# A change to a kernel

A Trainium2 kernel in raw Bass. Each change is traced through the code before it is run; then its result is given, and at the end why.

## The inputs

From the reference program:

~~~python
D_MODEL = 2048
BATCH = 1
SEQ = 256
DEPTH = 1
CHUNK = 64
RET_WIDTH = D_MODEL // 2
RET_HEADS = 8
RET_HEAD_DIM = RET_WIDTH // RET_HEADS
SSM_WIDTH = D_MODEL - RET_WIDTH
SSM_GROUP = 16
SSM_GROUPS = SSM_WIDTH // SSM_GROUP
SSM_STATE = 64
D_FF = -(-8 * D_MODEL // (3 * 256)) * 256
IN_WIDTH = 4 * RET_WIDTH + SSM_WIDTH
ROPE_BASE = 10000.0
EPS = 1e-6
kernel_name = "hybrid_retention_s5_block"
_drawn_inputs = setup_inputs
def setup_inputs(seed: int = 0) -> dict:
    key = jax.random.key(seed)
    ks = jax.random.split(key, 24)
    f32 = jnp.float32
    L = DEPTH
    def nrm(k, shape, scale):
        return jax.random.normal(k, shape, f32) * scale
    def gain(k, shape):
        return 1.0 + 0.02 * jax.random.normal(k, shape, f32)
    n = jnp.arange(SSM_STATE, dtype=f32)
    return {
        "x": nrm(ks[0], (BATCH, SEQ, D_MODEL), 1.0),
        "norm_mix_g": gain(ks[1], (L, D_MODEL)),
        "w_in": nrm(ks[2], (L, D_MODEL, IN_WIDTH), D_MODEL ** -0.5),
        "ret_gn_g": gain(ks[3], (L, RET_WIDTH)),
        "ssm_a_re": -0.5 + 0.01 * nrm(ks[4], (L, SSM_GROUPS, SSM_STATE), 1.0),
        "ssm_a_im": math.pi * n + 0.01 * nrm(ks[5], (L, SSM_GROUPS, SSM_STATE), 1.0),
        "ssm_log_dt": jax.random.uniform(ks[6], (L, SSM_GROUPS), f32, math.log(1e-3), math.log(1e-1)),
        "ssm_b_re": nrm(ks[7], (L, SSM_GROUPS, SSM_STATE, SSM_GROUP), (2 * SSM_GROUP) ** -0.5),
        "ssm_b_im": nrm(ks[8], (L, SSM_GROUPS, SSM_STATE, SSM_GROUP), (2 * SSM_GROUP) ** -0.5),
        "ssm_c_re": nrm(ks[9], (L, SSM_GROUPS, SSM_GROUP, SSM_STATE), (2 * SSM_STATE) ** -0.5),
        "ssm_c_im": nrm(ks[10], (L, SSM_GROUPS, SSM_GROUP, SSM_STATE), (2 * SSM_STATE) ** -0.5),
        "ssm_d": nrm(ks[11], (L, SSM_WIDTH), 1.0),
        "ssm_w_glu": nrm(ks[12], (L, SSM_WIDTH, SSM_WIDTH), SSM_WIDTH ** -0.5),
        "ssm_b_glu": nrm(ks[13], (L, SSM_WIDTH), 0.01),
        "ssm_out_g": gain(ks[14], (L, SSM_WIDTH)),
        "w_out": nrm(ks[15], (L, D_MODEL, D_MODEL), D_MODEL ** -0.5),
        "norm_ffn_g": gain(ks[16], (L, D_MODEL)),
        "w_gate": nrm(ks[17], (L, D_MODEL, D_FF), D_MODEL ** -0.5),
        "w_up": nrm(ks[18], (L, D_MODEL, D_FF), D_MODEL ** -0.5),
        "w_down": nrm(ks[19], (L, D_FF, D_MODEL), D_FF ** -0.5),
        "norm_final_g": gain(ks[20], (D_MODEL,)),
    }
def setup_inputs(seed=0):
    import zlib
    import numpy as np
    out = dict(_drawn_inputs(seed))
    spreads = {}
    factors = {'norm_mix_g': 2.801,
     'ret_gn_g': 54.652,
     'ssm_a_re': 200.0,
     'ssm_b_glu': 45.616,
     'ssm_out_g': 100.96,
     'norm_ffn_g': 18.974,
     'norm_final_g': 23.685,
     'ssm_a_im': 44.008,
     'ssm_log_dt': 45.848,
     'ssm_b_re': 61.48,
     'ssm_b_im': 60.192,
     'ssm_c_re': 60.696,
     'ssm_c_im': 61.384}
    for name, (base, spread) in spreads.items():
        noise = np.random.default_rng([zlib.crc32(name.encode()), seed]).standard_normal(out[name].shape)
        drawn = base * np.exp(spread * noise) if base else spread * noise
        out[name] = __import__('jax').numpy.asarray(drawn.astype(out[name].dtype))
    for name, factor in factors.items():
        out[name] = (out[name] * factor).astype(out[name].dtype)
    return out
~~~

## The kernel

This version passes the check below. Parts that the changes do not touch are left out, as marked.

~~~python
from contextlib import ExitStack
import numpy as np
import concourse.bass as bass
from concourse import mybir
P = 128
D_MODEL = 2048
SEQ = 256
TOK = SEQ // P
CHUNK = 64
HEADS = 8
HEAD_DIM = 128
RET_W = D_MODEL // 2
GROUPS, STATE, CH = 64, 64, 16
D_FF = -(-8 * D_MODEL // (3 * 256)) * 256
IN_W = 5 * RET_W
KB = D_MODEL // P
NCOL = 512
# ... lines 18 to 22 left out
RAW = 4
SPL = 4
CK = 2 * NCOL
GRP = KB // 2
# ... lines 27 to 33 left out
FFN0 = SSM0 + N_OUT
FG = D_FF // NCOL
# ... lines 36 to 42 stand in the diff
B_P2, B_P3, B_P4, B_P5, B_P1, B_P6, B_P7 = range(7)
COMBO_AT = tuple(FFN0 + 3 + 3 * c for c in range(4))
RING = 6
# ... lines 46 to 51 left out
VEC_COLS = 128
# ... lines 53 to 92 left out
GLU_ORDER = ((0, 0), (1, 0), (0, 1), (1, 1), (2, 0), (2, 1), (3, 0), (3, 1))
# ... lines 94 to 98 left out
COLS_MOVED = 3
PAIRS = [(a, b) for a in range(4) for b in range(4)]
# ... lines 101 to 108 left out
def build(nc, A, out):
# ... lines 110 to 121 left out
    def sem(name):
        return ctx.enter_context(nc.semaphore(name))
    with ctx:
# ... lines 125 to 127 left out
        actA_hi = sb("actA_hi", [P, 8, SEQ], F32R)
        actA_lo = sb("actA_lo", [P, 8, SEQ], F32R)
# ... lines 130 to 136 stand in the diff
                    [("state", [P, GROUPS, NCH], F32), ("swapped", [P, GROUPS, NCH], F32)],
                    [("below_kT", [P, GROUPS, NCH], F32), ("kT", [P, HEADS, SEQ], F32)],
                    [("warm", [P, NCOL], F32)])
        x2, state, swapped, kT, warm = (m[k] for k in ("x2", "state", "swapped", "kT", "warm"))
        m = overlay([("qT", [P, HEADS, SEQ], F32)], [("ff_turned", [P, 4, TOK, 4, 32], F32), ("ff_moved", [P, TOK, 4, 4, 32], F32)], [("u_tok", [P, TOK, 1024], F32)],
# ... lines 142 to 144 left out
        ff_turned, ff_moved = m["ff_turned"], m["ff_moved"]
# ... lines 146 to 149 left out
        s_mixed = [[m["sA_hi"][:, i] for i in range(2)], [m["sA_lo"][:, i] for i in range(2)]]
# ... lines 151 to 161 left out
        v, sg, uT, x_tok, g_final, mix_lo = (m[k] for k in ("v", "sg", "uT", "x_tok", "g_final", "mix_lo"))
        cos, sin, y1 = (cosA, m["cosB"]), (sinA, m["sinB"]), m["y1"]
        m = overlay(
# ... lines 165 to 168 left out
             ("wb1", [P, BG, LOC, CH], F32), ("wb2", [P, BG, LOC, CH], F32)],
            [("x_in", [P, X_IN], F32)],
# ... lines 171 to 179 stand in the diff
        vec = x_in[:, 0:N_VEC]
        par = x_in[:, PAR_COL:PAR_COL + 3 * GROUPS].rearrange("p (a g) -> p a g", a=3)
        wb = [m[k] for k in ("wb0", "wb1", "wb2")]
        y1T_parts = ((y1A_hi, y1A_lo), (y1B_hi, y1B_lo))
        m = overlay(
            [("b_im", [P, GROUPS, CH], F32), ("above_b_im", [P, 2, GROUPS, CH], F32), ("b_re", [P, GROUPS + 1, CH], F32),
# ... lines 186 to 194 stand in the diff
        sb("to_128", [P, 16])
# ... lines 196 to 199 left out
            [("sB_hi", [P, 2, 4, P], F32R), ("sB_lo", [P, 2, 4, P], F32R)],
# ... lines 201 to 206 stand in the diff
                    [("raw_more", [P, 2, CK], F32)])
# ... lines 208 to 226 left out
        ps = ctx.enter_context(nc.psum_tensor("ps", [P, 8, NCOL], F32))
# ... lines 228 to 230 left out
        d_raw = [sem(f"d_raw{i}") for i in range(RING)]
        d_xT = [sem(f"d_xT{i}") for i in range(KB // 2)]
        d_uTst = [sem(f"d_uTst{i}") for i in range(2)]
        d_u = [sem(f"d_u{i}") for i in range(2)]
        d_xtok = [sem(f"d_xtok{i}") for i in range(TOK)]
        d_b, d_c = sem("d_b"), sem("d_c")
        d_swap_back = [sem(f"d_swap_back{i}") for i in range(2)]
        d_dec = [sem(f"d_dec{i}") for i in range(2)]
        d_ktab = [sem(f"d_ktab{i}") for i in range(TBUF)]
        d_kst = [sem(f"d_kst{i}") for i in range(2)]
        d_rope, d_dsk, d_ident, d_xres, d_gfin, d_out = (sem(n) for n in (
            "d_rope", "d_dsk", "d_ident", "d_xres", "d_gfin", "d_out"))
        names = (
            "first_high high_done low_done pe_done xh_ready xl_ready proj_free dve_step pool_step angles_ready turn_step decays_ready scanned state_ready "
            "const_ready warm_ready table_ready c_ready ss_ready rstd_mix_ready rstd_ssm_ready rstd_ffn_ready rstd_fin_ready dt_ready trig_in_ready "
# ... lines 246 to 258 stand in the diff
        def x_cols(kb):
            first = VEC_COLS + SEQ * kb + (3 * GROUPS if kb >= 2 else 0)
            return slice(first, first + SEQ)
        def in_col(n):
            return IN_COLS[n // GRP]
        def chunk_source(n):
# ... lines 265 to 267 left out
            elif n < RET0:
                pair, half_ = GLU_ORDER[n - GLU0]
# ... lines 270 to 285 left out
        def h2_column(c, part):
            if c < 2:
                return (actA_hi, actA_lo)[part][:, 4 * c:4 * c + 4]
            return (h2B_hi, h2B_lo)[part][:, 4 * c - 8:4 * c - 4]
        def count(turn, each, n):
            return n if turn is None else turn * each + n
        def mixed_at(c):
# ... lines 293 to 301 stand in the diff
            return (actB_hi, actB_lo)[part][:, kb - 8, :]
# ... lines 303 to 310 left out
        def landed(c, turn=None):
            before = 16 * (LOOP0 // RAW) if c % RING < RAW else 0
# ... lines 313 to 330 left out
        def move(eng, pairs, turned, moved, landed):
            for a, b in pairs:
                eng.dma_start(moved[32 * b:32 * b + 32, :, a].rearrange("p t k j -> p t (k j)"),
                              turned[32 * a:32 * a + 32, b].rearrange("p t k j -> p t (k j)")).then_inc(landed, 16)
        @block.sync
        def _(sp):
# ... lines 337 to 348 left out
            def before(n):
# ... lines 350 to 389 left out
            def down(j, c):
                col, k = divmod(c - 2 * GRP, 2)
# ... lines 392 to 398 left out
            def turn(j, last=False):
                for c in range(RING, TURN + RING):
                    sp.wait_ge(S["low_done"], j * TURN + (LOOP0 + c - RING + 1))
                    if c < TURN:
                        refill(c, gate_up(j, c) if c < 2 * GRP else down(j, c))
                    elif last:
                        refill(c, down(j + 1, c - TURN + 2 * GRP))
                    else:
                        refill(c, gate_up(j + 1, c - TURN))
                    if last and c == TURN + RING - 4:
                        sp.wait_ge(S["turned"], COLS_MOVED + FG)
                        move(sp, PAIRS[0:8], ff_turned, ff_moved, d_last)
# ... lines 411 to 413 left out
            sp.wait_ge(S["mix_free"], 1 + NM * (FG - 1))
# ... lines 415 to 423 left out
        def _(act):
            def high(n):
                act.wait_ge(d_raw[n % RAW], 16 * (n // RAW + 1))
                if n >= SPL:
                    act.wait_ge(S["pe_done"], n - SPL + 1)
                if n == 0:
                    nc.scalar.activation(w_hi[:, 0, 0:NCOL], raw[:, 0, 0:NCOL], ACT.Copy).then_inc(S["first_high"], 1)
                    nc.scalar.activation(w_hi[:, 0, NCOL:], raw[:, 0, NCOL:], ACT.Copy).then_inc(S["high_done"], 1)
                    return
                nc.scalar.activation(w_hi[:, n % SPL], raw[:, n % RAW], ACT.Copy).then_inc(S["high_done"], 1)
            def loop_high(c, turn=None, at=slice(0, CK)):
                act.wait_ge(*landed(c, turn))
                act.wait_ge(S["pe_done"], count(turn, TURN, LOOP0 + c - SPL + 1))
                nc.scalar.activation(w_hi[:, c % SPL, at], raw_of(c)[:, at], ACT.Copy).then_inc(S["high_done"], 1)
            def mix_high(c, turn=None):
                q = mixed_at(c)
# ... lines 440 to 447 stand in the diff
                    loop_high(c + 1, turn, slice(NCOL, CK))
                    mix_high(c, turn)
                else:
# ... lines 451 to 459 stand in the diff
                    nc.scalar.activation(act_block(kb, 0), x_in[:, x_cols(kb)], ACT.Copy, scale=vec[:, V_MIX + kb:V_MIX + kb + 1]
# ... lines 461 to 463 left out
            nc.scalar.activation(half[:, 0:1], warm[:, 0:1], ACT.Copy).then_inc(S["table_ready"], 1)
            def ret_out(p):
                act.wait_ge(S["head_mm"], 2 * p + 2)
                nc.scalar.activation(ret[:, 2 * p:2 * p + 2].rearrange("p h s -> p (h s)"), ps[:, 7],
                                     ACT.Copy).then_inc(S["out_free"], 1)
# ... lines 469 to 490 left out
            def side(n):
# ... lines 492 to 511 left out
                if 0 <= evac < len(IN_COLS):
# ... lines 513 to 517 left out
                    for t in range(TOK):
                        src = ps[:, 2 * (gi % 2) + t]
                        scale = rstd[:, R_MIX, t:t + 1]
                        half_ = (c % 2) * NCOL
# ... lines 522 to 541 left out
                for b in range(NB):
# ... lines 543 to 563 left out
                    if n == V_AT[b] + 4:
# ... lines 565 to 567 left out
                        sums = ps[:, 7, 0:2 * P].rearrange("p (a s) -> p a s", a=2)
# ... lines 569 to 627 left out
            def y1T_out(r):
                h, part = divmod(r, 2)
# ... lines 630 to 637 left out
            def glu_pair(p):
                act.wait_ge(S["pe_done"], GLU0 + GLU_END[p])
# ... lines 640 to 643 left out
            def glu_half(q):
                act.wait_ge(S["zT_ready"], q + 1)
                nc.scalar.activation(sqT[:, 4 * q:4 * q + 4], zT[:, 4 * q:4 * q + 4], ACT.Square
                                     ).then_inc(S["sqT_ready"], 1)
                for c in range(4):
                    c8 = 4 * q + c
                    nc.scalar.activation(actB_hi[:, c8], zT[:, c8], ACT.Copy,
                                         scale=vec[:, V_OUTG + c8:V_OUTG + c8 + 1]).then_inc(S["ssm_hi"], 1)
# ... lines 652 to 658 left out
            def h2_high(c):
# ... lines 660 to 662 left out
                else:
                    act.wait_ge(S["h2_mm"], c + 1 - COLS_MOVED)
                for k in range(4):
                    kb = 4 * c + k
# ... lines 667 to 673 stand in the diff
                    nc.scalar.activation(sqT[:, 0:2].rearrange("p a s -> p (a s)"),
                                         x2[:, t, NCOL * c:NCOL * (c + 1)], ACT.Square,
                                         accum_out=ss4[:, 0, c, t:t + 1]).then_inc(S["x2_sq"], 1)
# ... lines 677 to 685 left out
            def silu_first():
                act.wait_ge(S["pe_done"], FFN0 + GRP)
                for t in range(TOK):
                    nc.scalar.activation(ff_act[:, t], ps[:, t], ACT.Silu, scale=rstd[:, R_FFN, t:t + 1]
                                         ).then_inc(S["silu_ready"], 1)
            def first_product(j):
                act.wait_ge(S["mix_free"], j * NM + (NM + 1))
                act.wait_ge(S["mix_low"], j * NM + NM)
                nc.scalar.activation(mix[:, 0], ps[:, B_P1], ACT.Copy).then_inc(S["p1_ready"], 1)
            def silu(j):
                act.wait_ge(S["turned"], j + (COLS_MOVED + 1))
                act.wait_ge(S["sum_step"], j * 4 + 4)
# ... lines 698 to 703 stand in the diff
                                     ).then_inc(S["ffT_hi_ready"], 1)
            act.wait_ge(S["rstd_ffn_ready"], 1)
            silu_first()
            for n in range(FFN0 + GRP + 4, LOOP0):
                high(n)
                for c in range(4):
                    if n == COMBO_AT[c] + 2:
# ... lines 711 to 723 stand in the diff
                        silu(j)
                    if c == GRP + SPL + 3:
                        ffT_high(j + 1)
                    if last and c == 2 * GRP + 9:
                        act.wait_ge(d_last, MOVED // 2)
# ... lines 729 to 735 stand in the diff
                loop_high(TURN + c, FG - 2)
            for i, (t, at) in enumerate(LAST_ORDER):
                act.wait_ge(S["last_added"], i + 1)
# ... lines 739 to 752 left out
        def _(dve):
# ... lines 754 to 763 left out
            def loop_low(c, turn=None, at=slice(0, CK)):
                dve.wait_ge(S["high_done"], count(turn, TURN, LOOP0 + c + 1))
                tt(w_lo[:, c % SPL, at], raw_of(c)[:, at], w_hi[:, c % SPL, at].bitcast(F32), ALU.subtract
                   ).then_inc(S["low_done"], 1)
# ... lines 768 to 964 left out
            def y1_low(q):
                dve.wait_ge(S["y1T_hi_ready"], q + 1)
                hi, lo = y1T_parts[q]
                tt(lo[:], y1T[:, 4 * q:4 * q + 4], hi[:].bitcast(F32), ALU.subtract).then_inc(S["y1T_lo_ready"], 1)
            def glu_half(q):
                dve.wait_ge(S["sig_ready"], 4 * q + 4)
                at = slice(4 * q, 4 * q + 4)
                tt(zT[:, at], zT[:, at], y1T[:, at], ALU.mult).then_inc(S["zT_ready"], 1)
                dve.wait_ge(S["ssm_hi"], 4 * q + 4)
                dve.wait_ge(S["zT_ready"], q + 1)
                for c in range(4 * q, 4 * q + 4):
                    gain_low(actB_lo[:, c], zT[:, c], V_OUTG + c, actB_hi[:, c]).then_inc(S["ssm_lo"], 1)
# ... lines 977 to 982 left out
            def h2_low(c):
                for k in range(4):
                    kb = 4 * c + k
                    if k % 2 == 0:
                        dve.wait_ge(S["h2_hi"], kb + 2)
                    gain_low(col_block(h2(kb, 1), c), turned_col(c, k), V_FFN + kb, col_block(h2(kb, 0), c)
                             ).then_inc(S["h2_lo"], 1)
            def out_col_ret(c):
                if c == 0:
                    dve.wait_ge(d_xres, 16)
# ... lines 993 to 1008 stand in the diff
                for t in range(TOK):
                    last = stt(ff_act[:, t], ps[:, 4 + t], rstd[:, R_FFN, t:t + 1], ff_act[:, t], ALU.mult, ALU.mult)
                last.then_inc(S["ff_ready"], 1)
            def ff(count):
                dve.wait_ge(S["silu_ready"], count * 2)
                for t in range(TOK):
                    last = stt(ff_act[:, t], mix[:, 2 * t + 1], rstd[:, R_FFN, t:t + 1], ff_act[:, t], ALU.mult, ALU.mult)
                last.then_inc(S["ff_ready"], 1)
            def h_column(c):
# ... lines 1018 to 1042 stand in the diff
                dve.wait_ge(*landed(c + 1, turn))
                if c % TURN // 2 != MIXED[0]:
                    dve.wait_ge(S["mix_low"], count(turn, NM, q))
                elif turn is not None:
                    dve.wait_ge(S["ff_ready"], turn + 2)
                blocks = raw_pairs[c // 2 % (RING // 2)].rearrange("p s (b n) -> p (s b) n", b=2)
                b11, b21, b12 = (blocks[:, i] for i in range(3))
                tt(mix[:, 0:2], b12.unsqueeze(1).to_broadcast([P, 2, NCOL]), blocks[:, 0::3], ALU.subtract
                   ).then_inc(S["mix_step"], 1)
                dve.wait_ge(S["mix_step"], count(turn, 3 * NM, 3 * q + 1))
                tt(mix[:, 2], b11, mix[:, 1], ALU.subtract).then_inc(S["mix_step"], 1)
                dve.wait_ge(S["mix_step"], count(turn, 3 * NM, 3 * q + 2))
                tt(mix[:, 3], b21, mix[:, 2], ALU.subtract).then_inc(S["mix_step"], 1)
# ... lines 1056 to 1062 stand in the diff
                dve.wait_ge(S["sum_step"], j * 4 + 1)
                tt(mix[:, 2], ps[:, B_P7], mix[:, 1], ALU.add).then_inc(S["sum_step"], 1)
            def last_sums(j):
                dve.wait_ge(S["pe_done"], j * TURN + (LOOP0 + 2 * GRP))
                dve.wait_ge(S["sum_step"], j * 4 + 2)
                tt(mix[:, 1::2], mix[:, 1:3], ps[:, B_P5].unsqueeze(1).to_broadcast([P, 2, NCOL]), ALU.add
                   ).then_inc(S["sum_step"], 1)
                dve.wait_ge(S["sum_step"], j * 4 + 3)
                tt(mix[:, 0:3], ps[:, B_P2:B_P4 + 1], mix[:, 0:3], ALU.add).then_inc(S["sum_step"], 1)
            def turn_blocks(count, moved):
                dve.wait_ge(S["ff_ready"], count)
                if moved is not None:
                    dve.wait_ge(d_moved, moved)
                else:
                    dve.wait_ge(d_cols[2], MOVED // 2)
# ... lines 1078 to 1084 stand in the diff
                    dve.wait_ge(d_cols[c - 2], MOVED // 2)
                    dve.wait_ge(d_cols_pool[c - 2], MOVED // 2)
                turned_blocks(col_turned[c % 2], x2[:, :, NCOL * c:NCOL * (c + 1)])
            def turned_blocks(to, x):
                for t in range(TOK):
                    last = nc.vector.transpose(to[:, :, t].rearrange("p b k j -> p k b j"),
                                               x[:, t].rearrange("p (k b j) -> p k b j", k=4, b=4))
                last.then_inc(S["turned"], 1)
            def ffT_low(count):
# ... lines 1094 to 1105 stand in the diff
                if n == 6:
                    angles()
# ... lines 1108 to 1149 left out
                if n == RET0 + SQUARES_AT:
                    dve.wait_ge(S["sqT_ready"], 2)
                    for k in (4, 2):
                        if k < 4:
                            dve.wait_ge(S["sq_added"], 1)
                        tt(sqT[:, 0:k], sqT[:, 0:k], sqT[:, k:2 * k], ALU.add).then_inc(S["sq_added"], 1)
                if n == RET0 + SQUARES_AT + 5:
                    dve.wait_ge(S["ssq_mm"], 1)
                    ts(ss[:, R_SSM], ps[:, 4, 0:TOK], 1 / RET_W, EPS, ALU.mult, ALU.add).then_inc(S["ssq_ready"], 1)
# ... lines 1159 to 1184 left out
            def pair_low(c, turn=None):
                loop_low(c, turn)
                if mixed_pair(c):
                    loop_low(c + 1, turn, slice(NCOL, CK))
                    mix_low(c, turn)
                else:
                    loop_low(c + 1, turn)
            pair_low(0)
            mix_sums(2)
# ... lines 1194 to 1201 stand in the diff
                        mix_sums(c, j)
                    pair_low(c, j)
                d = 2 * GRP
                loop_low(d, j)
                ffT_low(j + 1)
                loop_low(d + 1, j)
                first_sums(j)
                last_sums(j)
# ... lines 1210 to 1242 stand in the diff
            turn(FG - 2, last=True)
# ... lines 1244 to 1250 stand in the diff
            def gain_col(col):
                at = slice(NCOL * col, NCOL * (col + 1))
                dve.wait_ge(S["last_added"], 2 * col + 2)
                tt(x_gain[:, :, at], x2[:, :, at], g_final[:, at].unsqueeze(1).to_broadcast([P, TOK, NCOL]),
                   ALU.mult).then_inc(S["gain_done"], 1)
            def add_part(i):
# ... lines 1257 to 1263 stand in the diff
                t, at = LAST_ORDER[i]
                dve.wait_ge(S["last_added"], i + 1)
                tt(x_gain[:, t, at], x2[:, t, at], g_final[:, at], ALU.mult).then_inc(S["gain_done"], 1)
# ... lines 1267 to 1297 left out
        def _(pool):
# ... lines 1299 to 1374 left out
            pool.wait_ge(S["ssq_ready"], 1)
            rsqrt(rstd[:, R_SSM], ss[:, R_SSM], S["rstd_ssm_ready"])
            for c in range(COLS_MOVED):
                pool.wait_ge(S["turned"], c + 1)
                if c == 2:
                    pool.wait_ge(S["h2_lo"], 4)
                move(pool, PAIRS[8:], col_turned[c % 2], col_moved[c % 2], d_cols_pool[c])
            for c in range(1, 4):
                pool.wait_ge(S["x2_sq"], 2 * c + 2)
                link(tt(ss4[:, 0, 0], ss4[:, 0, 0], ss4[:, 0, c], ALU.add))
            link(ts(ss[:, R_FFN], ss4[:, 0, 0], 1 / D_MODEL, EPS, ALU.mult, ALU.add))
            rsqrt(rstd[:, R_FFN], ss[:, R_FFN], S["rstd_ffn_ready"])
# ... lines 1387 to 1395 stand in the diff
            mean = ss[:, R_FIN]
            link(tt(mean, ss4[:, 1, 0], ss4[:, 1, 1], ALU.add))
            link(ts(mean, mean, 1.0, EPS, ALU.mult, ALU.add))
            for t in range(TOK):
                one = slice(t, t + 1)
# ... lines 1401 to 1411 left out
        def _(pe):
# ... lines 1413 to 1417 left out
            def column_chunk(n, s, blocks, banks, first, last, frees=None):
                parts = [(k, t, slice(NCOL * k, NCOL * (k + 1)), slice(P * t, P * (t + 1))) for k in range(2) for t in range(TOK)]
# ... lines 1420 to 1426 left out
                ins.then_inc(S["pe_done"], 1)
            def chunk_by_kinds(n, blocks, banks, first, last):
                s = n % SPL
                parts = [(k, t, slice(NCOL * k, NCOL * (k + 1)), slice(P * t, P * (t + 1))) for k in range(2) for t in range(TOK)]
# ... lines 1431 to 1461 left out
            def plain_unit(u, s, fresh, done):
                (a11, a12), (a21, a22) = tokens(u, 0), tokens(u, 1)
                s3, s5 = ([s_plain[part][PLAIN.index(u)][:, i] for part in range(2)] for i in range(2))
                hi, lo = w_blocks(w_hi, s), w_blocks(w_lo, s)
# ... lines 1466 to 1471 left out
            def mixed_unit(u, s, q, turn, fresh, done):
# ... lines 1473 to 1479 left out
                hi, lo = ([x[:, q % 2, b] for b in range(4)] for x in (mix_hi, mix_lo))
# ... lines 1481 to 1587 left out
            def y_batch(b):
# ... lines 1589 to 1596 left out
                for a in range(2):
                    first = y_half(b).start + P * a
# ... lines 1599 to 1607 left out
            def y1_transposes(r):
                h, part = divmod(r, 2)
# ... lines 1610 to 1631 left out
            def channel_squares():
                pe.wait_ge(S["const_ready"], 1)
                pe.wait_ge(S["sq_added"], 2)
                pe.wait_ge(S["ret_lo"], 4)
                for t in range(TOK):
                    for k in range(2):
# ... lines 1638 to 1644 stand in the diff
                        at = (k % 2) * SEQ + t * P
                        col = P * (4 * c + k)
                        ins = tr(ps[:, 4 + 2 * (c % 2) + k // 2, at:at + P], x2[:, t, col:col + P], ident[:])
                ins.then_inc(S["h2_mm"], 1)
            def ff_transposes(count, bank=4):
                pe.wait_ge(S["ff_ready"], count)
# ... lines 1651 to 1699 left out
            for n in range(GLU0, RET0):
                pair, half_ = GLU_ORDER[n - GLU0]
                if half_ == 0:
                    if pair < 2:
                        pe.wait_ge(S["proj_free"], 18 + 2 * pair)
                    else:
                        pe.wait_ge(S["sig_ready"], 2 * (pair - 1))
                pe.wait_ge(S["y1T_lo_ready"], 1 + half_)
                ready(n)
                for k in range(4):
                    hi, lo = (x[:, k] for x in y1T_parts[half_])
                    for j in range(2):
                        at = slice(SEQ * k + P * j, SEQ * k + P * (j + 1))
                        o = ps[:, 2 * (pair % 2) + j, 0:SEQ]
                        first, last = half_ == 0 and k == 0, half_ == 1 and k == 3
                        mm(o, w_hi[:, n % SPL, at], hi, start=first, stop=False)
                        mm(o, w_hi[:, n % SPL, at], lo, start=False, stop=False)
                        ins = mm(o, w_lo[:, n % SPL, at], hi, start=False, stop=last)
                ins.then_inc(S["pe_done"], 1)
                side(n)
            for n in range(RET0, FFN0):
# ... lines 1721 to 1727 stand in the diff
                    pe.wait_ge(S["ret_lo"], 2 * i + 2)
                if part == 1 and c == 0 and i == 0:
                    pe.wait_ge(S["ssm_lo"], 8)
                ready(n)
                column_chunk(n, n % SPL, act_pair(8 * part + 2 * i), 2 * (c % 2), i == 0, i == 3)
                side(n)
# ... lines 1734 to 1742 stand in the diff
                column_chunk(n, n % SPL, h2_pair(2 * i), 4 * up, i == 0, i == GRP - 1,
                             frees="mix_free" if n == LOOP0 - 1 else None)
                side(n)
            def turn(j):
                shared, own = {B_P2, B_P3, B_P4, B_P5}, {B_P1, B_P6, B_P7}
                for u in range(GRP):
                    c = 2 * u
                    fresh = (shared if u == 0 else set()) | (own if u == MIXED[0] else set())
                    done = (shared if u == GRP - 1 else set()) | (own if u == MIXED[-1] else set())
                    if u == 0:
# ... lines 1753 to 1759 stand in the diff
                    else:
                        plain_unit(u, (LOOP0 + c) % SPL, fresh, done)
                for c in range(2 * GRP, TURN):
                    col, k = divmod(c - 2 * GRP, 2)
                    if c == 2 * GRP:
                        pe.wait_ge(S["ffT_lo_ready"], j + 1)
# ... lines 1766 to 1772 stand in the diff
            turn(FG - 2)
# ... lines 1774 to 1780 stand in the diff
                column_chunk(None, i % SPL, ff_pair(ffE_hi, ffE_lo, 2 * k), 6 - 2 * (col % 2), k == 0, k == 1)
            for i, (t, cols) in enumerate(LAST_ORDER[4:]):
                tok = slice(P * t, P * (t + 1))
                col, start = divmod(cols.start, NCOL)
                width = cols.stop - cols.start
                if i == 0:
                    pe.wait_ge(S["last_added"], 2)
# ... lines 1788 to 1818 left out
def kernel(**inputs):
# ... lines 1820 to 1827 left out
    def cols(name):
# ... lines 1829 to 1861 left out
~~~

## The check

Each version is built for the chip and then run in the instruction-level simulator with its race detector on. The run must end, and the outputs must be finite and agree with the reference within bounds. A version can fail by a data race, a semaphore race, a deadlock, NaN or inf, wrong values, a read of memory that it has not written, or a refusal by the build. The simulator fills memory that was never written with NaN and refuses most reads of bytes that still belong to an earlier tile. The race detector takes semaphore waits and drains, with what follows from them, as order. Queue order serves between TensorE's matmuls and transposes, except in the row-tile case below; on another engine it does not order a compute instruction's write after an earlier compute instruction's read, whatever the distance. It also counts as data races, when nothing orders them, two engines on one PSUM bank and 32-partition quadrant, reads included; two matmuls from different row tiles of one tiling mode into one bank and quadrant; and two Pool instructions in which different Q7 cores both read or both write the same 16 partitions, the cores being counted from each operand's start partition. A wait on an engine's compute instruction covers its earlier compute instructions. Most reads of SBUF or PSUM bytes last written under another tensor's name are refused, padding included.

## Change 1, to the kernel above

~~~diff
--- before.py
+++ after.py
@@ -36,7 +36,7 @@
 LOOP0 = FFN0 + 2 * GRP
 TURN = 3 * GRP
 TAIL0 = LOOP0 + TURN * (FG - 1)
-UNITS = "CSCSSCSC"
+UNITS = "CSSSCSSC"
 MIXED = tuple(u for u in range(GRP) if UNITS[u] == "S")
 PLAIN = tuple(u for u in range(GRP) if UNITS[u] == "C")
 NM = len(MIXED)
@@ -130,7 +130,9 @@
         m = overlay(
             [("actB_hi", [P, 8, SEQ], F32R), ("actB_lo", [P, 8, SEQ], F32R)],
             [("ffT_hi", [P, 4, SEQ], F32R), ("ffT_lo", [P, 4, SEQ], F32R), ("ff_act", [P, TOK, NCOL], F32), ("h_sum", [P, 4, SEQ], F32)],
+            [("below_col_a", [P, 3 * 1024], F32), ("col_a", [P, TOK, NCOL], F32)],
         )
+        col_a = m["col_a"]
         actB_hi, actB_lo, ffT_hi, ffT_lo, ff_act, h_sum = (
             m[k] for k in ("actB_hi", "actB_lo", "ffT_hi", "ffT_lo", "ff_act", "h_sum"))
         m = overlay([("x2", [P, TOK, D_MODEL], F32)],
@@ -171,9 +173,10 @@
             [("below_y1B_hi_room", [P, VEC_COLS], F32), ("y1B_hi", [P, 4, SEQ], F32R), ("y1B_lo", [P, 4, SEQ], F32R), ("between", [P, 8, SEQ], F32),
              ("y1A_hi", [P, 4, SEQ], F32R), ("y1A_lo", [P, 4, SEQ], F32R)],
             [("below_h2B_hi_room", [P, VEC_COLS], F32), ("h2B_hi", [P, 8, SEQ], F32R), ("h2B_lo", [P, 8, SEQ], F32R),
-             ("sC_hi", [P, 4, 2, P], F32R), ("sC_lo", [P, 4, 2, P], F32R)],
+             ("sC_hi", [P, 3, 2, P], F32R), ("sC_lo", [P, 3, 2, P], F32R), ("sD_hi", [P, 4, P], F32R), ("sD_lo", [P, 4, P], F32R)],
         )
-        s_plain = [[m["sC_hi"][:, i] for i in range(4)], [m["sC_lo"][:, i] for i in range(4)]]
+        s_last = m["sD_hi"], m["sD_lo"]
+        s_plain = [[m[name][:, i] for i in range(len(PLAIN))] for name in ("sC_hi", "sC_lo")]
         y1A_hi, y1A_lo, y1B_hi, y1B_lo, cl, k_tab, decays, wb_t, x_in, h2B_hi, h2B_lo = (
             m[k] for k in ("y1A_hi", "y1A_lo", "y1B_hi", "y1B_lo", "cl", "k_tab", "decays", "wb_t", "x_in",
                            "h2B_hi", "h2B_lo"))
@@ -186,9 +189,11 @@
              ("c", [P, 2, GROUPS, CH], F32), ("pr", [P, LOC + 1, GROUPS], F32), ("pi", [P, LOC + 1, GROUPS], F32)],
             [("qs", [P, TOK, NCOL], F32), ("qr", [P, TOK, NCOL], F32), ("rot", [P, TOK, NCOL], F32)],
             [("zT", [P, 8, SEQ], F32), ("sqT", [P, 8, SEQ], F32), ("y1T", [P, 8, SEQ], F32)],
-            [("mix_hi", [P, 2, 4, NCOL], F32R), ("mix", [P, 4, NCOL], F32), ("s_sum", [P, 6, P], F32)],
+            [("mix_hi", [P, 2, 4, NCOL], F32R), ("mix", [P, 4, NCOL], F32), ("s_sum", [P, 8, P], F32)],
+            [("below_col_b", [P, 3 * 2048], F32), ("col_b", [P, TOK, NCOL], F32)],
             [("x_gain", [P, TOK, D_MODEL], F32)],
         )
+        col_out = (col_a, m["col_b"])
         mix_hi, mix, s_sum = (m[k] for k in ("mix_hi", "mix", "s_sum"))
         b_im, b_re, c_tab, pr, pi = (m[k] for k in ("b_im", "b_re", "c", "pr", "pi"))
         qs, qr, rot, zT, sqT, y1T, x_gain = (m[k] for k in ("qs", "qr", "rot", "zT", "sqT", "y1T", "x_gain"))
@@ -201,6 +206,8 @@
         )
         for part, x in enumerate((m["sB_hi"], m["sB_lo"])):
             s_mixed[part] += [x[:, i] for i in range(2)]
+        for part in range(2):
+            s_mixed[part].append(s_last[part][:])
         wbT, dec, sT = (m[k] for k in ("wbT", "dec", "sT"))
         cl_slots = [cl[:, i] for i in range(CBUF)] + [m["cl_extra"][:]]
         m = overlay([("cl_t", [P, BG, LOC + 1, CH], F32), ("kst", [P, 2, 2, KPAD * CH], F32)],
@@ -246,13 +253,14 @@
             "trig_ready pow_ready uT_mm u_copied cl_ready wb_ready wb0_ready wb_mm k_mm wbT_ready "
             "kpsum_free kst_ready r8_ready b_pad_ready v_mm v_free qr_ready qk_mm qk_free score_mm sT_ready head_mm out_free "
             "bn_ready rret_ready ret_ready retT_mm ret_hi ret_lo y_mm y1_ready zero_ready vt_ready vT_mm y1T_mm y1T_ready y1T_hi_ready y1T_lo_ready sig_ready "
-            "zT_ready sqT_ready ssm_hi ssm_lo sq_added ssq_mm ssq_ready cols_added last_added h2_mm h2_hi h2_lo x2_sq silu_ready ff_ready "
+            "zT_ready sqT_ready ssm_hi ssm_lo sq_added ssq_mm ssq_ready col_done last_added h2_mm h2_hi h2_lo x2_sq silu_ready ff_ready "
             "turned ffT_mm ffT_hi_ready ffT_lo_ready fin_sq gain_done fin_ready fin1_ready last_mm "
             "h_summed s_summed s_hi s_lo mix_step mix_high mix_low mix_free p1_ready sum_step"
         ).split()
         d_moved = sem("d_moved")
         d_cols = [sem(f"d_cols{i}") for i in range(COLS_MOVED)]
         d_cols_pool = [sem(f"d_cols_pool{i}") for i in range(COLS_MOVED)]
+        d_added = [sem(f"d_added{i}") for i in range(2)]
         d_last, d_last_pool = sem("d_last"), sem("d_last_pool")
         S = {n: sem(n) for n in names}
         block = ctx.enter_context(nc.Block())
@@ -293,9 +301,14 @@
             return NM * (c // TURN) + MIXED.index(c % TURN // 2)
         def mixed_pair(c):
             return c % TURN < 2 * GRP and c % TURN // 2 in MIXED
-        def column_combos(c):
-            one = 2 * c if 2 * c in MIXED else 2 * c + 1
-            return MIXED.index(one), PLAIN.index(4 * c + 1 - one), one - 2 * c
+        def combo_parts(c):
+            first, parts = 0, []
+            for u in (2 * c, 2 * c + 1):
+                width = 4 if u in MIXED else 2
+                to = [s_mixed[part][MIXED.index(u)] if u in MIXED else s_plain[part][PLAIN.index(u)] for part in range(2)]
+                parts.append((s_sum[:, first:first + width], to))
+                first += width
+            return parts
         def act_block(kb, part):
             if kb < 8:
                 return (actA_hi, actA_lo)[part][:, kb, :]
@@ -440,8 +453,8 @@
                 for half_, step in ((slice(0, 2), 1), (slice(2, 4), 3)):
                     act.wait_ge(S["mix_step"], count(turn, 3 * NM, 3 * q + step))
                     if turn is not None and step == 1:
-                        act.wait_ge(S["mix_free"], count(turn, NM, q))
-                    nc.scalar.activation(mix_hi[:, q % 2, half_], mix[:, half_], ACT.Copy).then_inc(S["mix_high"], 1)
+                        act.wait_ge(S["mix_free"], count(turn, NM, q + (NM % 2 and q == NM)))
+                    nc.scalar.activation(mix_hi[:, q % NM % 2, half_], mix[:, half_], ACT.Copy).then_inc(S["mix_high"], 1)
             def pair_high(c, turn=None):
                 loop_high(c, turn)
                 if mixed_pair(c):
@@ -451,9 +464,8 @@
                     loop_high(c + 1, turn)
             def combo_high(c):
                 act.wait_ge(S["s_summed"], c + 1)
-                i, k, _ = column_combos(c)
-                nc.scalar.activation(s_mixed[0][i], s_sum[:, 0:4], ACT.Copy).then_inc(S["s_hi"], 1)
-                nc.scalar.activation(s_plain[0][k], s_sum[:, 4:6], ACT.Copy).then_inc(S["s_hi"], 1)
+                for sums, (hi, _) in combo_parts(c):
+                    nc.scalar.activation(hi, sums, ACT.Copy).then_inc(S["s_hi"], 1)
             def xh(r):
                 act.wait_ge(d_xT[r], 16)
                 for kb in (2 * r, 2 * r + 1):
@@ -667,7 +679,7 @@
                     nc.scalar.activation(col_block(h2(kb, 0), c), turned_col(c, k), ACT.Copy, scale=vec[:, V_FFN + kb:V_FFN + kb + 1]
                                          ).then_inc(S["h2_hi"], 1)
             def x2_square(c):
-                act.wait_ge(S["cols_added"], 5 + c)
+                act.wait_ge(S["col_done"], 5 + c)
                 for t in range(TOK):
                     if c or t:
                         act.wait_ge(S["x2_sq"], 2 * c + t)
@@ -698,6 +710,12 @@
                 for t in range(TOK):
                     nc.scalar.activation(ff_act[:, t], mix[:, 2 * t], ACT.Silu, scale=rstd[:, R_FFN, t:t + 1]
                                          ).then_inc(S["silu_ready"], 1)
+            def column_out(j, col, first=False):
+                act.wait_ge(S["pe_done"], j * TURN + (LOOP0 + 2 * GRP + 2 * col + 2))
+                if not (first and col < 2):
+                    act.wait_ge(d_added[col % 2], j * 32 + 16 * (col // 2))
+                b0 = 6 - 2 * (col % 2)
+                nc.scalar.activation(col_out[col % 2][:], ps[:, b0:b0 + 2], ACT.Copy).then_inc(S["col_done"], 1)
             def ffT_high(count):
                 act.wait_ge(d_moved, count * MOVED)
                 nc.scalar.activation(turned_view(ffT_hi[:]), moved_view, ACT.Copy
@@ -711,13 +729,17 @@
                         combo_high(c)
             for c in (0, 2):
                 pair_high(c)
-            def turn(j, last=False):
+            def turn(j, first=False, last=False):
                 for c in range(SPL, TURN + SPL):
+                    if c == TURN + 2:
+                        column_out(j, 3, first)
                     if c < 2 * GRP or c >= TURN and not last:
                         if c % 2 == 0:
                             pair_high(c, j)
                     else:
                         loop_high(c, j)
+                    if c in (2 * GRP + 5, 2 * GRP + 7, TURN + 1):
+                        column_out(j, (c - 2 * GRP - 5) // 2, first)
                     if c == 2 * GRP + 1:
                         first_product(j)
                     if c == 2 * GRP + 3:
@@ -729,7 +751,8 @@
                         act.wait_ge(d_last_pool, MOVED // 2)
                         nc.scalar.activation(turned_view(ffE_hi[:]), moved_view, ACT.Copy
                                              ).then_inc(S["ffT_hi_ready"], 1)
-            with act.Fori(0, FG - 2) as j:
+            turn(0, first=True)
+            with act.Fori(1, FG - 2) as j:
                 turn(j)
             turn(FG - 2, last=True)
             for c in range(SPL, GRP):
@@ -993,16 +1016,16 @@
                 dve.wait_ge(S["pe_done"], RET0 + 4 * (c + 1))
                 cols = x2[:, :, NCOL * c:NCOL * (c + 1)]
                 b0 = 2 * (c % 2)
-                tt(cols, ps[:, b0:b0 + 2], cols, ALU.add).then_inc(S["cols_added"], 1)
+                tt(cols, ps[:, b0:b0 + 2], cols, ALU.add).then_inc(S["col_done"], 1)
             def out_col_ssm(c):
                 if c == 0:
                     dve.wait_ge(S["rstd_ssm_ready"], 1)
                 dve.wait_ge(S["pe_done"], SSM0 + 4 * (c + 1))
-                dve.wait_ge(S["cols_added"], c + 1)
+                dve.wait_ge(S["col_done"], c + 1)
                 for t in range(TOK):
                     cols = x2[:, t, NCOL * c:NCOL * (c + 1)]
                     last = stt(cols, ps[:, 2 * (c % 2) + t], rstd[:, R_SSM, t:t + 1], cols, ALU.mult, ALU.add)
-                last.then_inc(S["cols_added"], 1)
+                last.then_inc(S["col_done"], 1)
             def ff_first():
                 dve.wait_ge(S["pe_done"], LOOP0)
                 dve.wait_ge(S["silu_ready"], 2)
@@ -1018,25 +1041,31 @@
                 tt(h_sum[:], h2_column(c, 0).bitcast(F32), h2_column(c, 1).bitcast(F32), ALU.add
                    ).then_inc(S["h_summed"], 1)
             def combos(c):
-                _, _, one = column_combos(c)
                 pair = h_sum[:].rearrange("p (u k) (t s) -> p u k t s", u=2, t=TOK)
-                (a11, a21), (a12, a22) = ([pair[:, one, k, t] for t in range(TOK)] for k in range(2))
-                plain = pair[:, 1 - one]
-                dve.wait_ge(S["h_summed"], 3 * c + 1)
+                done = sum(1 + 2 * (u in MIXED) for u in range(2 * c)) - c
+                dve.wait_ge(S["h_summed"], done + 1)
                 if c:
                     dve.wait_ge(S["s_lo"], 2 * c)
-                tt(s_sum[:, 0], a21, a22, ALU.add).then_inc(S["h_summed"], 1)
-                tt(s_sum[:, 2], a21, a11, ALU.subtract)
-                tt(s_sum[:, 4:6], plain[:, :, 0], plain[:, :, 1], ALU.subtract)
-                dve.wait_ge(S["h_summed"], 3 * c + 2)
-                tt(s_sum[:, 1], s_sum[:, 0], a11, ALU.subtract).then_inc(S["h_summed"], 1)
-                dve.wait_ge(S["h_summed"], 3 * c + 3)
-                tt(s_sum[:, 3], a12, s_sum[:, 1], ALU.subtract).then_inc(S["s_summed"], 1)
+                mixed = []
+                for i, (sums, _) in enumerate(combo_parts(c)):
+                    if 2 * c + i in MIXED:
+                        a11, a21, a12, a22 = (pair[:, i, k, t] for k in range(2) for t in range(TOK))
+                        tt(sums[:, 0], a21, a22, ALU.add).then_inc(S["h_summed"], 1)
+                        tt(sums[:, 2], a21, a11, ALU.subtract)
+                        mixed.append((sums, a11, a12))
+                    else:
+                        last = tt(sums, pair[:, i, :, 0], pair[:, i, :, 1], ALU.subtract)
+                for i, (sums, a11, _) in enumerate(mixed):
+                    dve.wait_ge(S["h_summed"], done + 2 + i)
+                    tt(sums[:, 1], sums[:, 0], a11, ALU.subtract).then_inc(S["h_summed"], 1)
+                for i, (sums, _, a12) in enumerate(mixed):
+                    dve.wait_ge(S["h_summed"], done + 2 + len(mixed) + i)
+                    last = tt(sums[:, 3], a12, sums[:, 1], ALU.subtract)
+                last.then_inc(S["s_summed"], 1)
             def combo_low(c):
-                i, k, _ = column_combos(c)
                 dve.wait_ge(S["s_hi"], 2 * c + 2)
-                tt(s_mixed[1][i], s_sum[:, 0:4], s_mixed[0][i].bitcast(F32), ALU.subtract).then_inc(S["s_lo"], 1)
-                tt(s_plain[1][k], s_sum[:, 4:6], s_plain[0][k].bitcast(F32), ALU.subtract).then_inc(S["s_lo"], 1)
+                for sums, (hi, lo) in combo_parts(c):
+                    tt(lo, sums, hi.bitcast(F32), ALU.subtract).then_inc(S["s_lo"], 1)
             def mix_sums(c, turn=None):
                 q = mixed_at(c)
                 dve.wait_ge(*landed(c, turn))
@@ -1056,7 +1085,7 @@
             def mix_low(c, turn=None):
                 q = mixed_at(c)
                 dve.wait_ge(S["mix_high"], count(turn, 2 * NM, 2 * q + 2))
-                tt(mix_lo[:, q % 2], mix[:], mix_hi[:, q % 2].bitcast(F32), ALU.subtract).then_inc(S["mix_low"], 1)
+                tt(mix_lo[:, q % NM % 2], mix[:], mix_hi[:, q % NM % 2].bitcast(F32), ALU.subtract).then_inc(S["mix_low"], 1)
             def first_sums(j):
                 dve.wait_ge(S["p1_ready"], j + 1)
                 tt(mix[:, 1], ps[:, B_P6], mix[:, 0], ALU.add).then_inc(S["sum_step"], 1)
@@ -1078,7 +1107,7 @@
                     dve.wait_ge(d_cols_pool[2], MOVED // 2)
                 turned_blocks(ff_turned, ff_act)
             def turn_column(c):
-                dve.wait_ge(S["cols_added"], 5 + c)
+                dve.wait_ge(S["col_done"], 5 + c)
                 if c == 0:
                     dve.wait_ge(S["ret_lo"], 8)
                 if c >= 2:
@@ -1094,12 +1123,6 @@
                 dve.wait_ge(S["ffT_hi_ready"], count)
                 tt(turned_view(ffT_lo[:]), moved_view,
                    turned_view(ffT_hi[:]).bitcast(F32), ALU.subtract).then_inc(S["ffT_lo_ready"], 1)
-            def down_col(chunks, before, c):
-                dve.wait_ge(S["pe_done"], chunks)
-                dve.wait_ge(S["cols_added"], before)
-                b0 = 6 - 2 * (c % 2)
-                cols = x2[:, :, NCOL * c:NCOL * (c + 1)]
-                tt(cols, ps[:, b0:b0 + 2], cols, ALU.add).then_inc(S["cols_added"], 1)
             def side(n):
                 if n == 3:
                     modulus()
@@ -1194,8 +1217,6 @@
             ff_first()
             pair_low(2)
             turn_blocks(1, None)
-            def down_add(j, col):
-                down_col(j * TURN + (LOOP0 + 2 * GRP + 2 * col + 2), j * 4 + (col + 5), col)
             def turn(j, last=False):
                 for c in range(SPL, 2 * GRP, 2):
                     if mixed_pair(c):
@@ -1210,33 +1231,25 @@
                 loop_low(d + 2, j)
                 loop_low(d + 3, j)
                 ff(j + 2)
+                loop_low(d + 4, j)
                 if last:
-                    loop_low(d + 4, j)
                     turn_blocks(FG, (FG - 1) * MOVED)
-                    down_add(j, 0)
                 else:
-                    down_add(j, 0)
-                    loop_low(d + 4, j)
                     turn_blocks(j + 2, (j + 1) * MOVED)
                 loop_low(d + 5, j)
                 loop_low(d + 6, j)
                 loop_low(d + 7, j)
-                down_add(j, 1)
                 if last:
                     loop_low(TURN, j)
                     loop_low(TURN + 1, j)
-                    down_add(j, 2)
                     dve.wait_ge(S["ffT_hi_ready"], FG)
                     tt(turned_view(ffE_lo[:]), moved_view, turned_view(ffE_hi[:]).bitcast(F32), ALU.subtract
                        ).then_inc(S["ffT_lo_ready"], 1)
                     loop_low(TURN + 2, j)
                     loop_low(TURN + 3, j)
-                    down_add(j, 3)
                 else:
                     pair_low(TURN, j)
-                    down_add(j, 2)
                     mix_sums(TURN + 2, j)
-                    down_add(j, 3)
                     pair_low(TURN + 2, j)
             with dve.Fori(0, FG - 2) as j:
                 turn(j)
@@ -1244,7 +1257,7 @@
             def add_col(col):
                 at = slice(NCOL * col, NCOL * (col + 1))
                 dve.wait_ge(S["pe_done"], TAIL0 + 2 * col + 2)
-                dve.wait_ge(S["cols_added"], 4 * (FG - 1) + col + 5)
+                dve.wait_ge(d_added[col % 2], 32 * (FG - 1) - 16 * (1 - col // 2))
                 for t in range(TOK):
                     tt(x2[:, t, at], ps[:, 6 - 2 * (col % 2) + t], x2[:, t, at], ALU.add
                        ).then_inc(S["last_added"], 1)
@@ -1257,7 +1270,8 @@
                 t, at = LAST_ORDER[i]
                 dve.wait_ge(S["last_mm"], i - 3)
                 if i == 4:
-                    dve.wait_ge(S["cols_added"], 4 * FG + 4)
+                    dve.wait_ge(d_added[0], 32 * (FG - 1))
+                    dve.wait_ge(d_added[1], 32 * (FG - 1))
                 tt(x2[:, t, at], ps[:, LAST_BANK[i - 4], 0:at.stop - at.start], x2[:, t, at], ALU.add
                    ).then_inc(S["last_added"], 1)
             def gain_part(i):
@@ -1387,9 +1401,14 @@
             for j in range(FG - 1):
                 pool.wait_ge(S["turned"], j + (COLS_MOVED + 1))
                 move(pool, PAIRS, ff_turned, ff_moved, d_moved)
-            pool.wait_ge(S["turned"], COLS_MOVED + FG)
-            pool.wait_ge(S["ffT_lo_ready"], FG - 1)
-            move(pool, PAIRS[8:], ff_turned, ff_moved, d_last_pool)
+                for col in range(4):
+                    pool.wait_ge(S["col_done"], 4 * j + 9 + col)
+                    pool.dma_start(x2[:, :, NCOL * col:NCOL * (col + 1)], col_out[col % 2][:], accum_op=ALU.add
+                                   ).then_inc(d_added[col % 2], 16)
+                    if j == FG - 2 and col == 0:
+                        pool.wait_ge(S["turned"], COLS_MOVED + FG)
+                        pool.wait_ge(S["ffT_lo_ready"], FG - 1)
+                        move(pool, PAIRS[8:], ff_turned, ff_moved, d_last_pool)
             pool.wait_ge(d_last_pool, MOVED // 2)
             nc.gpsimd.drain()
             pool.wait_ge(S["fin_sq"], 4)
@@ -1638,7 +1657,7 @@
                         ins = mm(ps[:, 4, t:t + 1], sqT[:, k, P * t:P * (t + 1)], ones[:], start=(k == 0), stop=(k == 1))
                 ins.then_inc(S["ssq_mm"], 1)
             def h2_transposes(c):
-                pe.wait_ge(S["cols_added"], 5 + c)
+                pe.wait_ge(S["col_done"], 5 + c)
                 pe.wait_ge(S["ssq_ready"], 1)
                 for k in range(4):
                     for t in range(TOK):
@@ -1721,7 +1740,7 @@
                 idx, i = divmod(n - RET0, 4)
                 c, part = idx % 4, idx // 4
                 if i == 0 and idx >= 2:
-                    pe.wait_ge(S["cols_added"], idx - 1)
+                    pe.wait_ge(S["col_done"], idx - 1)
                 if part == 0 and i == 0 and c < 2:
                     pe.wait_ge(S["sig_ready"], 6 + 2 * c)
                 if part == 0 and c == 0:
@@ -1734,9 +1753,9 @@
             for n in range(FFN0, LOOP0):
                 up, i = divmod(n - FFN0, GRP)
                 if n == FFN0:
-                    pe.wait_ge(S["cols_added"], 7)
+                    pe.wait_ge(S["col_done"], 7)
                 if n == FFN0 + GRP:
-                    pe.wait_ge(S["cols_added"], 8)
+                    pe.wait_ge(S["col_done"], 8)
                 if not up and i % 2 == 0:
                     pe.wait_ge(S["h2_lo"], 2 * i + 4)
                 ready(n)
@@ -1753,7 +1772,7 @@
                         pe.wait_ge(S["silu_ready"], (j + 1) * 2)
                     if u == MIXED[0]:
                         pe.wait_ge(S["ff_ready"], j + 1)
-                        pe.wait_ge(S["cols_added"], j * 4 + 8)
+                        pe.wait_ge(S["col_done"], j * 4 + 8)
                     ready(LOOP0 + c + 1, turn=j)
                     if u in MIXED:
                         mixed_unit(u, (LOOP0 + c) % SPL, mixed_at(c), j, fresh, done)
@@ -1766,7 +1785,7 @@
                         pe.wait_ge(S["sum_step"], j * 4 + 2)
                     ready(LOOP0 + c, turn=j)
                     if k == 0 and col >= 2:
-                        pe.wait_ge(S["cols_added"], j * 4 + (7 + col))
+                        pe.wait_ge(S["col_done"], j * 4 + (7 + col))
                     column_chunk(None, c % SPL, ff_pair(ffT_hi, ffT_lo, 2 * k), 6 - 2 * (col % 2), k == 0, k == 1)
             with pe.Fori(0, FG - 2) as j:
                 turn(j)
@@ -1774,7 +1793,7 @@
             for i in range(GRP // 2):
                 col, k = divmod(i, 2)
                 if k == 0:
-                    pe.wait_ge(S["cols_added"], 4 * (FG - 1) + 7 + col)
+                    pe.wait_ge(S["col_done"], 4 * (FG - 1) + 7 + col)
                 if i == 0:
                     pe.wait_ge(S["ffT_lo_ready"], FG)
                 ready(TAIL0 + i)
~~~

### Trace

1. Hunks in order.
- `UNITS` becomes "CSSSCSSC". With GRP = 8, MIXED = (1,2,3,5,6), PLAIN = (0,4,7), NM = 5 (was 4).
- The actB overlay gains `col_a`. The h2B overlay shrinks `sC_*` to 3 and adds `sD_*`. The mix overlay widens `s_sum` to 8 and adds `col_b`. `s_mixed` gets a fifth entry.
- `cols_added` becomes `col_done`; `d_added[2]` is new. `combo_parts` replaces `column_combos`.
- ACT: mix slots become `q % NM % 2`, `mix_free` gets an extra term, `combo_high` is rewritten, `column_out` is new, and turn 0 is peeled.
- DVE: `combos`, `combo_low` and `mix_low` change; `down_add` goes; `add_col`/`add_part` wait on `d_added`.
- Pool: accumulating DMAs into `x2`, with the last move placed after the (9, 0) DMA.
- PE: renamed waits only.

2. Constants. D_FF = 22·256 = 5632, so FG = 11 and TURN = 24. Turns are j = 0..9. `Fori(0, FG - 2)` runs 0..8 beside an explicit `turn(9)`; ACT now has 0, then `Fori(1, 9)`, then 9. The counts match.

3. Overlay offsets, in fp32 words. `h_sum` is at 3·1024 = 3072..4096; `col_a` is also at 3072..4096, clear of `ff_act` (2048..3072) and both ffT tensors. mix_hi is 4096 words and mix 2048, so `s_sum` is 6144..7168 and `col_b` 6144..7168. `x_gain` ends at 4096. `sC` starts at 128+4096 = 4224 and takes 1536 words, then `sD_hi` 5760..6272 and `sD_lo` 6272..6784. No tensor live during the loop is overlapped within the printed lists. Growth is at most 1 KiB and 2 KiB; the other terms are left out, so no total can be formed.

4. Is `col_a` or `col_b` written while DVE still reads `h_sum` or `s_sum`? The first `column_out(0, 0)` waits `pe_done` LOOP0+18, after turn 0's unit products. Those consume combinations that `combo_low(3)` makes from `s_sum`, after `combos(3)` read `h_sum`. The PE wait for them is in a left-out line. Both buffers are written whole by ACT under their own names before Pool reads them.

5. Do `combos` counts hold? `h_column` adds 1 and `combos` adds 2 per mixed unit. Column 0 has one mixed unit: 3 in all. Column 1: done = (1+3) − 1 = 3, two mixed units, increments 1+4, ending at 8. Column 2: done = 1+3+3+3 − 2 = 8. Column 3: 8+3 = 11, and the formula gives 14 − 3 = 11.
Within column 1, `sums[:, 1]` of i = 0 waits 5 and of i = 1 waits 6; the two adds produce 5 and 6. `sums[:, 3]` waits 7 and 8, which the middle steps produce. Each same-engine read after write therefore has a semaphore. The last subtraction carries `s_summed` and covers the earlier ones. Widths are 6, 8, 6, 6, within 8.
The operand order `for k ... for t` gives (k0t0, k0t1, k1t0, k1t1) = a11, a21, a12, a22, as before. Two ACT and two DVE increments per column still match `2 * c + 2` and `2 * c`.

6. Does an odd NM break the two mix slots? Over a turn q = 0..4 uses slots 0,1,0,1,0, and the prefetched q = 5 uses slot 5%5%2 = 0. PE later reads it as q = 0, slot `q % 2` = 0. Its previous reader is q = 4. `mix_free` starts with one increment from chunk LOOP0-1, so q = 4 done makes 5j+6. The wait is 5j + 5 + True = 5j+6. For q = 1 the wait is 5j+1, while the slot's last reader (q = 3 of the turn before) gave 5j. For q = 2 the wait is 5j+2, meaning q = 0 done. For q = 4 it is 5j+4, meaning q = 2 done. `mix_lo` is written after `mix_high`, so it inherits these.

7. Single `mix` buffer with three adjacent mixed pairs: `mix_sums(4, j)` waits `mix_low` 5j+1, `mix_sums(6, j)` waits 5j+2; both earlier lows come first on DVE. `mix_sums(26, j)` waits `ff_ready` j+2, after `ff(j + 2)`. `first_product` waits `mix_free` 5j+6 and `mix_low` 5j+5, both the turn's totals. At q = 2, DVE depends on ACT, which depends on PE unit 1; that unit needs chunks 2 and 3, `mix_low` 5j+1, `ff_ready` j+1 and `col_done` 4j+8, all issued earlier. No cycle.

8. PSUM. B_P2..B_P5 are banks 0..3, B_P1 = 4, B_P6 = 5, B_P7 = 6. Down columns use 6,7 / 4,5 / 6,7 / 4,5. `column_out(j, col)` waits LOOP0+24j+18, 20, 22, 24, the chunks ending each column. PE overwrites banks 6,7 for col 2 only after `col_done` 4j+9, and col 3 after 4j+10. The next turn's own banks wait 4(j+1)+8 = all four evacuations. DVE's `first_sums` on banks 5 and 6 precede col 0 by `sum_step` 4j+2, and `last_sums` reads only 0..3. TAIL waits 47 and 48 cover cols 2 and 3 of turn 9. ACT may read fp32 PSUM into SBUF.

9. Does `col_done` mix incrementers? DVE makes 1..8. ACT's ninth follows a PE chunk behind PE's wait for 8. Ordered.

10. Buffer reuse and the shared DMA semaphore. The Trainium skill's DMA page warns that two DMAs in flight on one semaphore make intermediate counts meaningless, and that an accumulate must not overlap another access of its bytes. `d_added[0]` gets 16 at (j,0) and 16 at (j,2). `column_out(j, 0)` waits 32j, `column_out(j, 2)` waits 32j+16, and Pool issues only after the resulting `col_done`. So one DMA per semaphore is in flight. For j = 0 only cols 0 and 1 skip the wait; col 2 waits 16 and col 3 waits 16.
The same chain orders (j+1, col) on `x2` after (j, col). Issue is from Pool, as the same page requires for an accumulate; both sides are SBUF [128, 2, 512] fp32.

11. Earlier users of `x2` before the first DMA: `x2_square` is earlier on ACT, the DVE transposes are covered by `turned`, PE's col 3 transposes by `pe_done`, the `out_col_ssm` writes by `col_done` 8. Later users: `add_col(0)` and `add_col(1)` wait 320 − 16 = 304 = 32·9+16, the (9, col) DMA; a further increment cannot start before 304, since ACT waits for it. `add_part` at i = 4 waits 320 on both, covering cols 2 and 3.

12. Do Pool's new waits block a move? Move j is issued before turn j's columns. ACT needs it at c = 15 of turn j. Move j+1 follows `col_done` 4j+12, given at c = 26 of turn j, where `column_out(j, 3)` needs PE chunks 22 and 23, whose weights are converted, and `d_added[1]` at 32j+16, from the (j,1) DMA issued earlier. DVE's `turn_blocks(j + 2)` wants only move j. No cycle.

13. Last turn. Pool issues (9,0) at `col_done` 45, then waits `turned` 14, from `turn_blocks(FG)` after `ff(11)`, needing move 9 (issued) and nothing from later columns. ACT at c = 25 runs `column_out(9, 2)`, needing `d_added[0]` 304 from the DMA issued before that wait, then waits `d_last_pool`. Pool's move follows `turned` 14 and `ffT_lo_ready` 10. DVE reaches `turned` 14 before its wait for `ffT_hi_ready` 11. `column_out(9, 3)` needs `d_added[1]` 304, from (9,1) after the move. All close.

14. Waits removed with `down_add`: `loop_low` writes to `w_lo` stay ordered by `high_done`, behind ACT's `pe_done` wait. `ffT_high` follows `loop_high(15, j)`, which waits LOOP0+24j+12, past the previous turn's ffT reads. `sp.wait_ge(S["mix_free"], 1 + NM * (FG - 1))` = 51 equals 1 + 5·10.

15. Weighing. No fault follows from the printed lines. The riskiest new access is the read-modify-write of `x2` from two staging buffers; it closes by `act.wait_ge(d_added[col % 2], j * 32 + 16 * (col // 2))` together with `pool.wait_ge(S["col_done"], 4 * j + 9 + col)`. What remains open is small space growth and left-out PE lines that index the fifth mixed entry. The forecast is a pass.

Verdict before the run: it passes the check (chance of passing: 84 in 100).

### Result

The version passed the check. It also gave the right result on a Trainium2 chip.

## Why change 1 passed

A near version deadlocked:

~~~text
DeadlockException: Deadlock detected!
simulate(): machine quiescent with 9 timeline(s) still parked — deadlock:
  Core 0: ACT waits for PL, PL waits for ACT.
  The program has branches, so an instruction said to be still to come may never run.
  Core 0: ACT is stuck at I-1901 (Activation, kernel.py:752): d_last_pool (Sem146) is 0 and must be >= 128. PL I-3686 (DMACopy, kernel.py:346) would add 16, but comes 2 instructions after I-3683, where PL is stuck; 7 more instructions would add to it.
[cut]
~~~

From that version to this one:

~~~diff
--- before.py
+++ after.py
@@ -454,6 +454,6 @@
                     act.wait_ge(S["mix_step"], count(turn, 3 * NM, 3 * q + step))
                     if turn is not None and step == 1:
-                        act.wait_ge(S["mix_free"], count(turn, NM, q))
-                    nc.scalar.activation(mix_hi[:, q % 2, half_], mix[:, half_], ACT.Copy).then_inc(S["mix_high"], 1)
+                        act.wait_ge(S["mix_free"], count(turn, NM, q + (NM % 2 and q == NM)))
+                    nc.scalar.activation(mix_hi[:, q % NM % 2, half_], mix[:, half_], ACT.Copy).then_inc(S["mix_high"], 1)
             def pair_high(c, turn=None):
                 loop_high(c, turn)
@@ -1086,5 +1086,5 @@
                 q = mixed_at(c)
                 dve.wait_ge(S["mix_high"], count(turn, 2 * NM, 2 * q + 2))
-                tt(mix_lo[:, q % 2], mix[:], mix_hi[:, q % 2].bitcast(F32), ALU.subtract).then_inc(S["mix_low"], 1)
+                tt(mix_lo[:, q % NM % 2], mix[:], mix_hi[:, q % NM % 2].bitcast(F32), ALU.subtract).then_inc(S["mix_low"], 1)
             def first_sums(j):
                 dve.wait_ge(S["p1_ready"], j + 1)
@@ -1406,7 +1406,8 @@
                     pool.dma_start(x2[:, :, NCOL * col:NCOL * (col + 1)], col_out[col % 2][:], accum_op=ALU.add
                                    ).then_inc(d_added[col % 2], 16)
-            pool.wait_ge(S["turned"], COLS_MOVED + FG)
-            pool.wait_ge(S["ffT_lo_ready"], FG - 1)
-            move(pool, PAIRS[8:], ff_turned, ff_moved, d_last_pool)
+                    if j == FG - 2 and col == 0:
+                        pool.wait_ge(S["turned"], COLS_MOVED + FG)
+                        pool.wait_ge(S["ffT_lo_ready"], FG - 1)
+                        move(pool, PAIRS[8:], ff_turned, ff_moved, d_last_pool)
             pool.wait_ge(d_last_pool, MOVED // 2)
             nc.gpsimd.drain()
~~~

The tightest place is the last turn, j = 9. At c = 25 ACT runs `column_out(9, 2)`, then `act.wait_ge(d_last_pool, MOVED // 2)`. Only at c = 26 does `column_out(9, 3)` give the 48th `col_done`. Pool must therefore issue its half of the last move before it waits for 48.

The line `if j == FG - 2 and col == 0:` does this. The move follows the (9, 0) DMA, issued at `col_done` 45, and needs only `turned` 14 and `ffT_lo_ready` 10, which DVE reaches without the later columns. ACT's own wait before `column_out(9, 2)`, `d_added[0]` at 304, is met by that (9, 0) DMA.

The near version placed the move after all four columns. Its message has ACT at I-1901 with `d_last_pool` 0 and 128 needed, which is `MOVED // 2` = 8 moves of 16. PL's first such DMACopy, I-3686, stands behind I-3683. I-3683 is likely the column 3 DMA waiting for `col_done` 48; the message gives no semaphore for it. ACT could not give 48 before its wait ended.

The deciding rule comes from the code and the message: an engine blocked at a wait reaches nothing later in its stream, increments included.

The trace in hindsight. The forecast was right. Step 13 decided it: it follows Pool from `col_done` 45 to the move and ACT from `column_out(9, 2)` to the `d_last_pool` wait, leaving `column_out(9, 3)` for later. Step 15 ranks the `x2` accumulate as riskiest instead; step 10 closes that with one DMA in flight per `d_added` semaphore.

Recounted: `h_summed` bases 3, 8 and 11; the prefetched mixed pair's wait at 5j+6; `d_added` at 304 and 320. 

Step 4 rested partly on a left-out PE wait, and step 3 could form no space total. The pass on simulator and chip settles the space, and no fault showed from the left-out PE lines that read the fifth mixed entry.

To carry over. When a change adds waits to one engine's stream ahead of a move that another engine awaits, list both streams for the last trip. Check that every increment needed before the move is issued ahead of the other engine's wait for it.
